# A change to a kernel

A Trainium2 kernel in raw Bass. Each change is traced through the code before it is run; then its result is given, and at the end why.

## The inputs

From the reference program:

~~~python
D_MODEL = 1024
BATCH = 1
SEQ = 256
DEPTH = 1
GRID_W = 64
CTX_LEN = 256
NORM_EPS = 1e-6
ROPE_BASE = 10000.0
MASK_VALUE = -1e30
DA_HEADS = 4
DA_HEAD_DIM = 64
Q_BLOCK = 128
WA_HEADS = 8
WA_KV_HEADS = 2
WA_GROUP = WA_HEADS // WA_KV_HEADS
WA_HEAD_DIM = 64
WINDOW = 128
BAND_BLOCK = WINDOW
QA_COLS = DA_HEADS * 2 * DA_HEAD_DIM
KA_COLS = DA_HEADS * 2 * DA_HEAD_DIM
VA_COLS = DA_HEADS * 2 * DA_HEAD_DIM
QB_COLS = WA_HEADS * WA_HEAD_DIM
KB_COLS = WA_KV_HEADS * WA_HEAD_DIM
VB_COLS = WA_KV_HEADS * WA_HEAD_DIM
IN_COLS = QA_COLS + KA_COLS + VA_COLS + QB_COLS + KB_COLS + VB_COLS
SPLIT_POINTS = [QA_COLS, QA_COLS + KA_COLS, QA_COLS + KA_COLS + VA_COLS,
                QA_COLS + KA_COLS + VA_COLS + QB_COLS,
                QA_COLS + KA_COLS + VA_COLS + QB_COLS + KB_COLS]
DA_OUT = DA_HEADS * 2 * DA_HEAD_DIM
WA_OUT = WA_HEADS * WA_HEAD_DIM
MIX_WIDTH = DA_OUT + WA_OUT
N_EXPERTS = 32
TOP_K = 4
D_EXPERT = 1024
SWIGLU_LIMIT = 7.0
MOBA_HEADS = 8
def setup_inputs(seed=0):
    out = dict(first_inputs(seed))
    for name, value in second_inputs(seed + 1).items():
        if name != "x":
            out[name + "_2"] = value
    return out
def setup_inputs(seed=0):
    import zlib
    import numpy as np
    out = dict(_drawn_inputs(seed))
    spreads = {}
    factors = {'norm1_g': 2.961,
     'lam_k1': 8.0,
     'lam_q2': 8.0,
     'sink': 64.0,
     'b_router': 3.815,
     'b_gate_up': 8.0,
     'b_down': 22.104,
     'norm_mem_2': 3.091,
     'ffn_conv_b_2': 3.446,
     'subln_g': 3.0,
     'swa_sinks_2': 4.478}
    for name, (base, spread) in spreads.items():
        noise = np.random.default_rng([zlib.crc32(name.encode()), seed]).standard_normal(out[name].shape)
        drawn = base * np.exp(spread * noise) if base else spread * noise
        out[name] = __import__('jax').numpy.asarray(drawn.astype(out[name].dtype))
    for name, factor in factors.items():
        out[name] = (out[name] * factor).astype(out[name].dtype)
    return out
~~~

## The kernel

This version passes the check below. Parts that the changes do not touch are left out, as marked.

~~~python
from contextlib import ExitStack
import numpy as np
# ... lines 3 to 8 stand in the diff
ACT = mybir.ActivationFunctionType
AX = mybir.AxisListType
P = 128
D = 1024
KC = D // P
T = 256
TT = T // P
GRID_W = 64
EPS = 1e-6
HD = 64
# ... lines 19 to 22 left out
N_EXPERTS = 32
# ... lines 24 to 27 left out
FFN = 2816
FC = FFN // P
SWIGLU_LIMIT = 7.0
SWIGLU_ALPHA = 1.702
# ... lines 32 to 37 stand in the diff
         ("mix_pre", 8), ("mix_post", 8), ("ffn_pre", 8), ("ffn_post", 8), ("mem_g", 8), ("subln", 1),
         ("conv_w", 132), ("conv_b", 44), ("cvec", 16), ("w_router", 256), ("lam", 256), ("sink", 8),
# ... lines 40 to 45 left out
AT_X = 0
# ... lines 47 to 56 left out
AT_G, AT_LIN, AT_SIGM, AT_U, AT_A, AT_AT, AT_Y = 16384, 16896, 17408, 17920, 18432, 18944, 19456
AT_PICK, AT_GT, AT_LAM = 19968, 20224, 23040
# ... lines 59 to 69 stand in the diff
    with ctx:
        def sb(name, shape, dt=F32):
# ... lines 72 to 80 stand in the diff
        scale2 = sb("scale2", [P, KC])
        csig = sb("csig", [P, 16])
        lamv = sb("lamv", [P, 4])
# ... lines 84 to 89 left out
        rsum = sb("rsum", [P, 2, 2])
# ... lines 91 to 105 left out
        most_i = sb("most_i", [P, 1], I32)
        ps = ctx.enter_context(nc.psum_tensor("ps", [P, 8, 512], F32))
        bias_rows = nc.dram_tensor("bias_rows", [16, 512], F32)
# ... lines 109 to 119 stand in the diff
                return v.rearrange("p (a b c) -> p a b c", a=shape[0], b=shape[1])
            return v
        def slot(u, a):
            return ring[:, u % RING, :].rearrange("p (a n) -> p a n", a=a)
        ident = col("ident")
        cos, sin = col("cos"), col("sin")
        xT = buf(AT_X, KC, T)
# ... lines 127 to 148 left out
        sq_m = buf(AT_PT + 1536, 2, T)
        sq2, sq3, sq4 = buf(AT_SQ2, 2, T), buf(AT_SQ3, 2, T), buf(AT_SQ4, 2, T)
        h, k_me, v_me = buf(AT_H, KC, T), buf(AT_KME, 4, T), buf(AT_VME, TT, 512)
# ... lines 152 to 163 stand in the diff
        small_in, x_in, ctx_in, bucket_in = sem("small_in"), sem("x_in"), sem("ctx_in"), sem("bucket_in")
        slot_full = [sem(f"slot_full{i}") for i in range(RING)]
        ada_mm, moe_units, more_units = sem("ada_mm"), sem("moe_units"), sem("more_units")
# ... lines 167 to 187 left out
        tm_mm, tm_set = sem("tm_mm"), sem("tm_set")
# ... lines 189 to 203 stand in the diff
                self.s_ready, self.sel_ready = sem(pre + "s_ready"), sem(pre + "sel_ready")
# ... lines 205 to 223 left out
        first = [blocks(w_mod, 512 * u, 512) for u in range(4)]
# ... lines 225 to 229 left out
        first += [blocks(w_mod, 512 * u, 512) for u in range(4, 12)]
        U_OUT = len(first)
        first += [blocks(w_out, 512 * u, 512) for u in range(2)]
# ... lines 233 to 257 stand in the diff
        COPIED = [i for i, (n, _) in enumerate(JOBS) if n[0] in "kv"]
# ... lines 259 to 274 left out
        def turn(kind, a, c=0):
# ... lines 276 to 279 left out
        KV_JOBS = (("k", 0, U_KV, 0), ("v", 0, U_KV + 1, 1), ("v", 1, U_KV + 1, 0), ("k", 1, U_KV2, 6))
        def kv_at(a):
# ... lines 282 to 293 stand in the diff
        NORM1, NORM_MEM, NORM2, NORM_FINAL, NORM_PRE, NORM_POST, NORM_FFN, NORM_LAST = range(8)
        def chain(engine, done):
            count = [0]
            def link(ins):
                count[0] += 1
                ins.then_inc(done, 1)
                engine.wait_ge(done, count[0])
            return link
        block = ctx.enter_context(nc.Block())
        freed = [(ada_mm, n + 1) for n in range(4)]
# ... lines 304 to 313 stand in the diff
                if u >= RING:
                    sp.wait_ge(*freed[u - RING])
                sp.dma_start(dst, src).then_inc(slot_full[u % RING], 16)
            gu_rows = w_gu.rearrange("e (k p) n -> e p k n", p=P)
            dn_rows = w_dn.rearrange("e (k p) n -> e p k n", p=P)
            def expert_unit(e, q):
                if q < 4:
                    return slot(U_MOE + q, 2), gu_rows[e, :, 2 * q:2 * q + 2, :]
                return slot(U_MOE + q, 4), dn_rows[e, :, 4 * (q - 4):4 * (q - 4) + 4, :]
            sp.dma_start(xT, io["xT"]).then_inc(x_in, 16)
# ... lines 324 to 330 stand in the diff
                for q in range(UNITS_EXPERT):
                    sp.wait_ge(moe_units, e * UNITS_EXPERT + (q + 1 - RING))
                    sp.dma_start(*expert_unit(e, q)).then_inc(slot_full[(U_MOE + q) % RING], 16)
            sp.wait_ge(most_set, 1)
            count = sp.value_load(most_i[0:1, 0:1], min_val=0, max_val=T)
            with sp.If(count > SLOTS):
                sp.wait_ge(moe_units, UNITS_EXPERT * N_EXPERTS)
                with sp.Fori(0, ROUNDS_MORE) as r:
                    with sp.Fori(0, N_EXPERTS) as e:
                        sp.wait_ge(more_units, r * (UNITS_EXPERT * N_EXPERTS) + e * UNITS_EXPERT + 1)
                        for q in range(UNITS_EXPERT):
# ... lines 342 to 348 stand in the diff
            sp.wait_ge(o_out, 16 * KC)
        def bias_loads(engine, group, landed):
            for qt in range(TT):
                keys, at = P * (qt + 1), P * qt
                for quad in range(4):
                    q_last = P * qt + 32 * quad + 31
                    src = bass.AP(bias_rows, 512 * 8 * group + T - 1 - q_last, [[1, 32], [512, 8], [1, keys]])
                    engine.dma_start(bias[32 * quad:32 * quad + 32, :, at:at + keys], src).then_inc(landed, 16)
# ... lines 357 to 366 left out
        def _(pe):
            def mm(out_, lhsT, rhs, start, stop, **kw):
                return nc.tensor.matmul(out_, lhsT, rhs, start=start, stop=stop, **kw)
# ... lines 370 to 373 left out
            def sum_squares(norm, src, bank, width, k0=0, k1=KC):
                for k in range(k0, k1):
                    pe.wait_ge(sq_set, KC * norm + k + 1)
                    mm(ps[:, bank, 0:width], ones[:], src[:, k % 2, :], k == 0, k == KC - 1).then_inc(sq_used, 1)
# ... lines 378 to 593 left out
            def round_pe(S, r, first):
# ... lines 595 to 614 left out
                with pe.Fori(0, N_EXPERTS // 2) as i:
                    for j in range(2):
# ... lines 617 to 621 left out
                        for n in range(2):
                            for half in range(2):
                                at = 1024 * half + 512 * n
                                mm(ps[SLOTS * half:SLOTS * half + SLOTS, n, :], esel, b_gu[:, at:at + 512], True, False)
                        for q in range(4):
# ... lines 627 to 629 left out
                            for kk in range(2):
                                k = 2 * q + kk
                                for n in range(2):
                                    for half in range(2):
                                        at = 1024 * half + 512 * n
# ... lines 635 to 676 left out
            with if_more(pe):
# ... lines 678 to 712 stand in the diff
            for n in range(C_EARLY):
                project_c(n)
            def scores_c(a):
# ... lines 716 to 722 stand in the diff
                for c in range(heads):
                    half = slice(HD * c, HD * c + HD)
# ... lines 725 to 732 left out
            def turn_c(a):
                kind, j, qt, keys, heads = step_c(a)
                if a >= 1:
                    pe.wait_ge(c_pts, a)
                pe.wait_ge(c_p, a + 1)
                nk = keys // P
# ... lines 739 to 745 stand in the diff
                nk = keys // P
# ... lines 747 to 769 left out
            pe.wait_ge(c_pvs, N_C)
# ... lines 771 to 779 stand in the diff
                    m = 2 * i + c
                    for k in range(4):
                        last = mm(ps[:, n % 2, T * c:T * c + T], w[:, k, P * m:P * m + P], oT[b][:, k, :],
# ... lines 783 to 845 stand in the diff
            A = nc.scalar.activation
            tables = [0]
            def load_table(func):
                at = tables[0]
# ... lines 850 to 896 left out
            def copy_job(n):
# ... lines 898 to 901 left out
                if name in ("ka", "kb"):
                    dst = ka if name == "ka" else kb
# ... lines 904 to 997 left out
            def round_act(S, r):
# ... lines 999 to 1006 left out
                with act.Fori(0, N_EXPERTS // 2) as i:
                    for j in range(2):
# ... lines 1009 to 1017 left out
                        A(aT_e, ps[:, 2, :].rearrange("p (a b) -> p a b", a=4), ACT.Copy).then_inc(S.at_ready, 1)
                        act.wait_ge(S.units, (r * N_EXPERTS + e) * UNITS_EXPERT + (UNITS_EXPERT + S.units0))
                        A(y_e, ps[:, 3, :], ACT.Copy).then_inc(S.y_ready, 1)
                act.wait_ge(S.round_done, r + 1)
            round_act(MAIN, 0)
            act.wait_ge(most_set, 1)
            with act.If(act.value_load(most_i[0:1, 0:1], min_val=0, max_val=T) > SLOTS):
# ... lines 1025 to 1044 stand in the diff
                act.wait_ge(x2_pre, k + 1)
                square(NORM_FINAL, k, sq2[:, k % 2], xT[:, k])
            root(NORM_FINAL)
# ... lines 1048 to 1057 stand in the diff
                    kind, j, qt, keys, heads = step_c(s)
                    nk = keys // P
                    act.wait_ge(c_pt, s + 1)
                    if s >= 2:
                        act.wait_ge(c_pv, s - 1)
                    A(pT_c[s % 2][:, 0:heads, 0:nk, :],
                      ps[:, 2, 0:P * heads * nk].rearrange("p (a b c) -> p a b c", a=heads, b=nk),
                      ACT.Copy).then_inc(c_pts, 1)
                if a < N_C:
                    kind, j, qt, keys, heads = step_c(a)
# ... lines 1068 to 1074 stand in the diff
                          scale=MEM_SCALE if kind == 2 else 1.0, accum_out=esum[:, b, c:c + 1]).then_inc(c_exp, 1)
                    if kind == 1:
                        for c in range(heads):
                            A(esink[:, b, c:c + 1], col("swa_sink")[:, 2 * j + c:2 * j + c + 1], ACT.Exp,
# ... lines 1079 to 1116 stand in the diff
                    act.wait_ge(y_mm, m // 2 + 1)
                square(NORM_LAST, m, sq4[:, m % 2], ps[:, 4 + m // 2, T * (m % 2):T * (m % 2) + T])
            root(NORM_LAST)
        @block.vector
        def _(dve):
# ... lines 1122 to 1138 left out
            V.tensor_scalar(shuf, ps[:, 7, :], 1.0 / D, EPS, ALU.mult, ALU.add).then_inc(ms_set, 1)
            dve.wait_ge(root_set, 1)
            link(V.reciprocal(r1, rope1))
            for k in range(KC):
                V.tensor_tensor(hx[:, k, 0:T], xT[:, k], r1[:, 0:T], ALU.mult)
# ... lines 1144 to 1152 stand in the diff
                return V.scalar_tensor_tensor(dst, src, g, rinv, ALU.mult, ALU.mult)
            def ada_columns(n, bank):
# ... lines 1155 to 1173 left out
            def rope(n):
# ... lines 1175 to 1178 left out
                if name in ("qa", "qb"):
                    w, dst = 2 * T, (qa if name == "qa" else qb)[:, 2 * i:2 * i + 2]
                else:
                    w, dst = T, (ka if name == "ka" else kb)[:, i:i + 1, 0:T]
# ... lines 1183 to 1350 left out
            for m in range(KC):
                V.scalar_tensor_tensor(xT[:, m], ps[:, 4 + m // 2, T * (m % 2):T * (m % 2) + T], modcol[:, 40 + m, 0:1],
                                       xT[:, m], ALU.mult, ALU.add).then_inc(x2_pre, 1)
# ... lines 1354 to 1362 stand in the diff
                banks = ps[:, 4 + 2 * b:4 + 2 * b + heads, 0:keys]
# ... lines 1364 to 1376 left out
                V.tensor_scalar(negm[:, b, 0:heads], mx[:, b, 0:heads], -MEM_SCALE if kind == 2 else -1.0, None,
                                ALU.mult).then_inc(c_max, 1)
            def normalise_c(s):
                kind, j, qt, keys, heads = step_c(s)
# ... lines 1381 to 1383 left out
                if kind == 1:
                    dve.wait_ge(c_sink, 2 * (s - 7))
# ... lines 1386 to 1401 stand in the diff
                chunks = slice(2 * i, 2 * i + 2)
                dve.wait_ge(br_mm, n + 1)
                src = ps[:, n % 2, :].rearrange("p (a b) -> p a b", a=2)
                if b == 0:
                    V.scalar_tensor_tensor(merged[:, chunks], gate[b][:, chunks], 1.0, src, ALU.add,
                                           ALU.mult).then_inc(br_used, 1)
                else:
                    V.scalar_tensor_tensor(part[n % 2], gate[b][:, chunks], 1.0, src, ALU.add,
                                           ALU.mult).then_inc(br_used, 1)
                    dve.wait_ge(br_used, n + 1)
# ... lines 1412 to 1430 stand in the diff
                    for tap, late in ((1, 1), (0, 2)):
                        for c in range(2):
                            ch = FC * two + 2 * n + c
                            src = ps[:, 2 * (n % 2) + two, T * c:T * c + T]
                            if tap:
                                dve.wait_ge(tap2_set, 4 * n + 2 * two + 2)
                            last = V.scalar_tensor_tensor(u[:, c, late:T], src[:, 0:T - late],
                                                          col("conv_w")[:, 44 * tap + ch:44 * tap + ch + 1], u[:, c, late:T],
                                                          ALU.mult, ALU.add)
                        if tap:
# ... lines 1441 to 1449 stand in the diff
                if k < KC:
                    times(y[:, k], ps[:, 4 + k // 2, T * (k % 2):T * (k % 2) + T],
                          col("ffn_post")[:, k:k + 1]).then_inc(y_set, 1)
                if k >= 1:
                    dve.wait_ge(y_set, k)
                    V.tensor_tensor(xT[:, k - 1], xT[:, k - 1], y[:, k - 1], ALU.add).then_inc(o_set, 1)
# ... lines 1456 to 1461 left out
def shape_constants():
    f = np.float32
    p = np.arange(P)
    tok = np.arange(T)
# ... lines 1466 to 1479 left out
    half = NUM_BUCKETS // 2
# ... lines 1481 to 1494 left out
    for name, src in (("b_mod", "b_mod"), ("norm1_g", "norm1_g"), ("norm2_g", "norm2_g"), ("final_g", "final_g"),
                      ("mix_pre", "norm_mix_pre_2"), ("mix_post", "norm_mix_post_2"), ("ffn_pre", "norm_ffn_pre_2"),
                      ("ffn_post", "norm_ffn_post_2"), ("mem_g", "norm_mem_2"), ("subln", "subln_g"),
                      ("conv_w", "ffn_conv_w_2"), ("conv_b", "ffn_conv_b_2")):
# ... lines 1499 to 1502 left out
    for name, src in (("sink", "sink"), ("swa_sink", "swa_sinks_2"), ("b_router", "b_router")):
# ... lines 1504 to 1524 left out
~~~

## The check

Each version is built for the chip and then run in the instruction-level simulator with its race detector on. The run must end, and the outputs must be finite and agree with the reference within bounds. A version can fail by a data race, a semaphore race, a deadlock, NaN or inf, wrong values, a read of memory that it has not written, or a refusal by the build. The simulator fills memory that was never written with NaN and refuses most reads of bytes that still belong to an earlier tile. The race detector takes semaphore waits and drains, with what follows from them, as order. Queue order serves between TensorE's matmuls and transposes, except in the row-tile case below; on another engine it does not order a compute instruction's write after an earlier compute instruction's read, whatever the distance. It also counts as data races, when nothing orders them, two engines on one PSUM bank and 32-partition quadrant, reads included; two matmuls from different row tiles of one tiling mode into one bank and quadrant; and two Pool instructions in which different Q7 cores both read or both write the same 16 partitions, the cores being counted from each operand's start partition. A wait on an engine's compute instruction covers its earlier compute instructions. Most reads of SBUF or PSUM bytes last written under another tensor's name are refused, padding included.

## Change 1, to the kernel above

~~~diff
--- before.py
+++ after.py
@@ -3,6 +3,7 @@
 import concourse.bass as bass
 from concourse import mybir
 F32 = mybir.dt.float32
+F32R = mybir.dt.float32r
 I32 = mybir.dt.int32
 U32 = mybir.dt.uint32
 ALU = mybir.AluOpType
@@ -32,6 +33,9 @@
 NUM_BUCKETS = 32
 RING = 6
 SLOT = 4096
+RING2 = RING - 1
+PART = 1024
+HI_PARTS = SLOT // PART
 UNITS_EXPERT = 6
 SMALL = [("ident", 128), ("tri", 128), ("cos", T), ("sin", T), ("wmask", 2 * P), ("iota_slot", 128),
          ("iota_expert", 32), ("b_mod", 48), ("norm1_g", 8), ("norm2_g", 8), ("final_g", 8),
@@ -59,11 +63,10 @@
 AT_SQ2 = 24320
 AT_H, AT_QMB, AT_KMB = 2048, 6144, 7168
 AT_VMB, AT_VSW, AT_KSW, AT_QSW, AT_QME = 13312, 14336, 14592, 15104, 16128
-AT_S2, AT_E2, AT_P2, AT_PT2, AT_OMB = 17152, 18176, 19200, 20224, 21248
-AT_OSW, AT_OME = 6144, 7168
+AT_S2, AT_E2, AT_PT2, AT_HI = 17152, 18176, 19200, 20224
 AT_GMB, AT_GSW, AT_GME = 8192, 22272, 10240
 AT_MERGED, AT_MIX, AT_SQ3 = 13312, 15360, 17408
-AT_FT, AT_UB, AT_GELU, AT_SQ4 = 4096, 9728, 11776, 12288
+AT_FT, AT_UB, AT_GELU, AT_SQ4, AT_FHI = 4096, 9728, 11776, 12288, 13312
 ARENA = 25088
 def build(nc, io, out):
     ctx = ExitStack()
@@ -72,9 +75,13 @@
             return ctx.enter_context(nc.sbuf_tensor(name, shape, dt))
         def sem(name):
             return ctx.enter_context(nc.semaphore(name))
-        ring = sb("ring", [P, RING, SLOT])
+        with nc.sbuf_tensor("ring", [P, RING, SLOT], F32) as ring:
+            pass
+        ring_r = sb("ring_r", [P, RING, SLOT], F32R)
+        with nc.sbuf_tensor("arena", [P, ARENA], F32) as arena:
+            pass
+        arena_r = sb("arena_r", [P, ARENA], F32R)
         small = sb("small", [P, SMALL_N])
-        arena = sb("arena", [P, ARENA])
         ones = sb("ones", [P, P])
         modcol = sb("modcol", [P, 48, 2])
         scale1 = sb("scale1", [P, KC, 2])
@@ -109,11 +116,11 @@
         def col(name):
             at, width = SMALL_AT[name]
             return small[:, at:at + width]
-        def buf(at, *shape):
+        def buf(at, *shape, of=arena):
             n = 1
             for s in shape:
                 n *= s
-            v = arena[:, at:at + n]
+            v = of[:, at:at + n]
             if len(shape) == 2:
                 return v.rearrange("p (a b) -> p a b", a=shape[0])
             if len(shape) == 3:
@@ -152,12 +159,15 @@
         q_mb, k_mb, v_mb = buf(AT_QMB, 4, T), buf(AT_KMB, 4, T), buf(AT_VMB, TT, 512)
         q_sw, k_sw, v_sw = buf(AT_QSW, 4, T), buf(AT_KSW, 2, T), buf(AT_VSW, TT, P)
         q_me = buf(AT_QME, 4, T)
-        s_c, e_c, p_c = buf(AT_S2, 2, 2, T), buf(AT_E2, 2, 2, T), buf(AT_P2, 2, 2, T)
+        s_c, e_c = buf(AT_S2, 2, 2, T), buf(AT_E2, 2, 2, T)
         pT_c = [buf(AT_PT2 + 512 * b, 2, 2, P) for b in range(2)]
-        oT = [buf(AT_OMB, 4, T), buf(AT_OSW, 4, T), buf(AT_OME, 4, T)]
+        oT = [q_mb, q_sw, q_me]
         gate = [buf(AT_GMB, KC, T), buf(AT_GSW, KC, T), buf(AT_GME, KC, T)]
         merged, mix = buf(AT_MERGED, KC, T), buf(AT_MIX, KC, T)
         fT = buf(AT_FT, FC, T)
+        x_hi, h_lo = buf(AT_HI, KC, T, of=arena_r), buf(AT_H, KC, T, of=arena_r)
+        merged_lo = buf(AT_MERGED, KC, T, of=arena_r)
+        f_hi, f_lo = buf(AT_FHI, FC, T, of=arena_r), buf(AT_FT, FC, T, of=arena_r)
         u_gate = [buf(AT_UB + 1024 * b, 2, T) for b in range(2)]
         u_val = [buf(AT_UB + 1024 * b + 512, 2, T) for b in range(2)]
         gelu = buf(AT_GELU, 2, T)
@@ -189,15 +199,18 @@
         rank_mm, rank_set, most_set = sem("rank_mm"), sem("rank_set"), sem("most_set")
         gt_mm, gt_set, mem_set = sem("gt_mm"), sem("gt_set"), sem("mem_set")
         x2_pre, x2_set, h_set = sem("x2_pre"), sem("x2_set"), sem("h_set")
-        c_mm, c_act = sem("c_mm"), sem("c_act")
+        w_hi_set, w_lo_set, part_mm, c_act = sem("w_hi_set"), sem("w_lo_set"), sem("part_mm"), sem("c_act")
+        h_hi_set, h_lo_set = sem("h_hi_set"), sem("h_lo_set")
+        mg_hi_set, mg_lo_set, f_hi_set, f_lo_set = (sem("mg_hi_set"), sem("mg_lo_set"), sem("f_hi_set"),
+                                                    sem("f_lo_set"))
         kv_mm, kv_act = sem("kv_mm"), sem("kv_act")
         c_sc, c_max, c_exp, c_sink, c_p = sem("c_sc"), sem("c_max"), sem("c_exp"), sem("c_sink"), sem("c_p")
         c_pt, c_pts, c_pv, c_pvs = sem("c_pt"), sem("c_pts"), sem("c_pv"), sem("c_pvs")
         br_mm, br_used, mg_set = sem("br_mm"), sem("br_used"), sem("mg_set")
-        mix_mm, mix_set, x3_set, h2_set = sem("mix_mm"), sem("mix_set"), sem("x3_set"), sem("h2_set")
-        up_mm, tap2_set, conv_set, gelu_set, f_set = (sem("up_mm"), sem("tap2_set"), sem("conv_set"),
+        mix_set, x3_set = sem("mix_set"), sem("x3_set")
+        tap2_set, conv_set, gelu_set, f_set = (sem("tap2_set"), sem("conv_set"),
                                                       sem("gelu_set"), sem("f_set"))
-        dn_mm, y_mm, y_set, o_set, o_out = sem("dn_mm"), sem("y_mm"), sem("y_set"), sem("o_set"), sem("o_out")
+        y_mm, y_set, o_set, o_out = sem("y_mm"), sem("y_set"), sem("o_set"), sem("o_out")
         class MoeSems:
             def __init__(self, pre):
                 self.gather_mm, self.x_ready = sem(pre + "gather_mm"), sem(pre + "x_ready")
@@ -233,25 +246,27 @@
         U_KV2 = len(first)
         first += [blocks(w_kv, 256, 256)]
         U_MOE = len(first)
-        U_C = U_MOE + UNITS_EXPERT * N_EXPERTS
-        V_IN = U_C
+        V_IN = 0
         second = [blocks(w_in2, 512 * u, 512) for u in range(4)] + [blocks(w_in2, 2048, 256)]
         second += [blocks(w_in2, 2304 + 512 * u, 512) for u in range(7)]
-        V_BR = U_C + len(second)
+        V_BR = len(second)
         second += [rows(io[n][0], 0, 4) for n in ("w_branch_moba_2", "w_branch_swa_2", "w_branch_mem_2")]
-        V_OUT = U_C + len(second)
+        V_OUT = len(second)
         second += [blocks(w_out2, 512 * u, 512) for u in range(2)]
-        V_UP = U_C + len(second)
+        V_UP = len(second)
         second += [blocks(w_up, 512 * u, 512) for u in range(FC // 2)]
-        V_DN = U_C + len(second)
+        V_DN = len(second)
         second += [rows(w_down2, 4 * u, min(4, FC - 4 * u)) for u in range((FC + 3) // 4)]
-        def unit_dst(u, src):
+        def unit_dst(index, src):
             n = 1
             for s in src.shape[1:]:
                 n *= s
-            return ring[:, u % RING, 0:n].rearrange("p (k n) -> p k n", k=src.shape[1])
+            return ring[:, index, 0:n].rearrange("p (k n) -> p k n", k=src.shape[1])
         def filled(u):
             return 16 * (u // RING + 1)
+        def filled_c(c):
+            before = len(range(c % RING2, U_MOE + UNITS_EXPERT * N_EXPERTS, RING))
+            return 16 * (before + c // RING2 + 1)
         JOBS = ([("qa", 0), ("qa", 1)] + [("ka", i) for i in range(4)] + [("va", i) for i in range(4)]
                 + [("qb", 0), ("qb", 1), ("kb", 0), ("kb", 1), ("vb", 0)])
         ROPED = [i for i, (n, _) in enumerate(JOBS) if n[0] in "qk"]
@@ -282,12 +297,34 @@
             return a - KV_STEP if KV_STEP <= a < ADA_STEP else None
         def ada_at(a):
             return 4 + a - ADA_STEP if ADA_STEP <= a < ADA_STEP + 8 else None
-        C_JOBS = ([("qmb", 0), ("qmb", 1), ("kmb", 0), ("kmb", 1),
-                   ("vmb", 0), ("vmb", 1), ("qsw", 0), ("qsw", 1), ("ksw", 0), ("vsw", 0), ("qme", 0), ("qme", 1)]
-                  + [("gate", i) for i in range(12)])
+        C_JOBS = ([("qmb", 0), ("qmb", 1), ("kmb", 0), ("kmb", 1), ("vmb", 0), ("vmb", 1), ("qsw", 0), ("qsw", 1),
+                   ("kvsw", 0), ("qme", 0), ("qme", 1)] + [("gate", i) for i in range(12)])
         C_EARLY, N_C = 6, 24
         def c_filler(a):
-            return C_EARLY + a if a < 14 else (C_EARLY + a - 2 if 16 <= a < 20 else None)
+            return C_EARLY + a if a < 13 else (C_EARLY + a - 3 if 16 <= a < 20 else None)
+        C_UNIT = {"qmb": 0, "kmb": 1, "vmb": 2, "qsw": 3, "kvsw": 4, "qme": 5}
+        PARTS = []
+        for name, i in C_JOBS:
+            u = V_IN + (C_UNIT[name] if name != "gate" else 6 + i // 2)
+            PARTS += [(u, 2 * P if name == "kvsw" else 512, 2 * (i % 2) + c) for c in range(2)]
+        J_OUT = len(PARTS) // 2
+        PARTS += [(V_OUT + m // 4, 512, m % 4) for m in range(KC)]
+        J_UP = len(PARTS) // 2
+        PARTS += [(V_UP + n, 512, m) for n in range(FC // 2) for m in range(4)]
+        J_DN = len(PARTS) // 2
+        PARTS += [(V_DN + f // 4, None, f % 4) for f in range(FC)]
+        N_JOBS = len(PARTS) // 2
+        def part_of(n, of):
+            c, width, i = PARTS[n]
+            v = of[:, c % RING2, :]
+            if width is None:
+                return v[:, PART * i:PART * i + PART].rearrange("p (k n) -> p k n", k=KC)
+            return v[:, 0:KC * width].rearrange("p (k n) -> p k n", k=KC)[:, :, P * i:P * i + P]
+        def part_hi(n):
+            at = PART * (n % HI_PARTS)
+            return ring_r[:, RING2, at:at + PART].rearrange("p (k n) -> p k n", k=KC)
+        def done(j):
+            return 2 * j + 2
         def step_c(a):
             kind, j, qt = a // 8, a % 8 // 2, a % 2
             return kind, j, qt, (T if kind == 2 else P * (qt + 1)), (1 if kind == 2 else 2)
@@ -304,10 +341,9 @@
         freed += [(proj_mm, 2), (proj_mm, 6), (proj_mm, 10), (proj_mm, 12), (proj_mm, 15)]
         freed += [(kv_mm, 1), (kv_mm, 3)]
         freed += [(ada_mm, n + 1) for n in range(4, 12)] + [(out_mm, 2), (out_mm, 4), (kv_mm, 4)]
-        freed += [(moe_units, n + 1) for n in range(UNITS_EXPERT * N_EXPERTS)]
-        freed += [(c_mm, 2 * n + 2) for n in range(12)]
-        freed += [(br_mm, 4 * n + 4) for n in range(3)] + [(mix_mm, 2), (mix_mm, 4)]
-        freed += [(up_mm, 2 * n + 2) for n in range(FC // 2)] + [(dn_mm, n + 1) for n in range((FC + 3) // 4)]
+        freed_c = [(br_mm, 4 * (c - V_BR) + 4) if V_BR <= c < V_OUT
+                   else (part_mm, 1 + max(n for n, part in enumerate(PARTS) if part[0] == c))
+                   for c in range(len(second))]
         @block.sync
         def _(sp):
             def load(u, dst, src):
@@ -324,7 +360,7 @@
             sp.dma_start(hx[:, :, T:2 * T], io["ctxT"]).then_inc(ctx_in, 16)
             sp.dma_start(memT, io["memT"]).then_inc(mem_in, 16)
             for u, src in enumerate(first):
-                load(u, unit_dst(u, src), src)
+                load(u, unit_dst(u % RING, src), src)
             for q in range(UNITS_EXPERT):
                 load(U_MOE + q, *expert_unit(0, q))
             with sp.Fori(1, N_EXPERTS) as e:
@@ -342,7 +378,12 @@
                             sp.dma_start(*expert_unit(e, q)).then_inc(more_full[(U_MOE + q) % RING], 16)
                 sp.wait_ge(more_units, ROUNDS_MORE * UNITS_EXPERT * N_EXPERTS + 1)
             for c, src in enumerate(second):
-                load(U_C + c, unit_dst(U_C + c, src), src)
+                at = c % RING2
+                if c < RING2:
+                    sp.wait_ge(moe_units, UNITS_EXPERT * (N_EXPERTS - 1) + (at - U_MOE) % RING + 1)
+                else:
+                    sp.wait_ge(*freed_c[c - RING2])
+                sp.dma_start(unit_dst(at, src), src).then_inc(slot_full[at], 16)
             for k in range(KC):
                 sp.wait_ge(o_set, k + 1)
                 sp.dma_start(out[:, k, :], xT[:, k, :]).then_inc(o_out, 16)
@@ -678,35 +719,41 @@
                 pe.sem_inc(more_units, 1)
                 with pe.Fori(0, ROUNDS_MORE) as r:
                     round_pe(MORE, r, None)
-            C_UNIT = {"qmb": (V_IN, 0), "kmb": (V_IN + 1, 0), "vmb": (V_IN + 2, 0),
-                      "qsw": (V_IN + 3, 0), "ksw": (V_IN + 4, 0), "vsw": (V_IN + 4, P), "qme": (V_IN + 5, 0)}
-            def project_c(n):
-                name, i = C_JOBS[n]
-                u, c0 = C_UNIT[name] if name != "gate" else (V_IN + 6 + i // 2, 0)
-                m0 = 2 * (i % 2)
-                w = ring[:, u % RING, 0:2048].rearrange("p (k n) -> p k n", k=KC) if u == V_IN + 4 else slot(u, KC)
-                pe.wait_ge(slot_full[u % RING], filled(u))
-                if n >= 2:
-                    pe.wait_ge(c_act, n - 1)
-                src = h
+            def split_product(o, hi, lo, x_hi_, x_lo_, first, last):
+                mm(o, hi, x_hi_, first, False, skip_group_check=True)
+                mm(o, hi, x_lo_, False, False, skip_group_check=True)
+                return mm(o, lo, x_hi_, False, last, skip_group_check=True)
+            def columns(n, o, hi, lo):
+                w_hi, w_lo = part_hi(n), part_of(n, ring_r)
+                pe.wait_ge(w_lo_set, n + 1)
+                for k in range(KC):
+                    if n == 0:
+                        pe.wait_ge(h_lo_set, k + 1)
+                    if n == 2 * J_UP:
+                        pe.wait_ge(h_lo_set, KC + k + 1)
+                    last = split_product(o, w_hi[:, k, :], w_lo[:, k, :], hi[:, k, :], lo[:, k, :], k == 0, k == KC - 1)
+                last.then_inc(part_mm, 1)
+            def rows_of(n, o, hi, lo):
+                w_hi, w_lo = part_hi(n), part_of(n, ring_r)
+                pe.wait_ge(w_lo_set, n + 1)
+                for t in range(TT):
+                    tok = slice(P * t, P * t + P)
+                    for k in range(KC):
+                        last = split_product(o[:, t], hi[:, k, tok], lo[:, k, tok], w_hi[:, k, :], w_lo[:, k, :], k == 0,
+                                             k == KC - 1)
+                last.then_inc(part_mm, 1)
+            def project_c(j):
+                name, i = C_JOBS[j]
+                if j >= 2:
+                    pe.wait_ge(c_act, j - 1)
                 for c in range(2):
-                    o = ps[:, n % 2, T * c:T * c + T]
-                    for k in range(KC):
-                        if n == 0 and c == 0:
-                            pe.wait_ge(h_set, k + 1)
-                        if name == "ksw":
-                            for half in range(2):
-                                last = mm(ps[HD * half:HD * half + HD, n % 2, T * c:T * c + T],
-                                          w[:, k, HD * c:HD * c + HD], src[:, k, :], k == 0, k == KC - 1)
-                        elif name == "vsw":
-                            last = mm(ps[:, n % 2, P * c:P * c + P], src[:, k, P * c:P * c + P], w[:, k, P:2 * P],
-                                      k == 0, k == KC - 1)
-                        elif name == "vmb":
-                            if c == 0:
-                                last = mm(ps[:, n % 2, :], src[:, k, P * i:P * i + P], w[:, k, :], k == 0, k == KC - 1)
-                        else:
-                            last = mm(o, w[:, k, P * (m0 + c):P * (m0 + c) + P], src[:, k, :], k == 0, k == KC - 1)
-                last.then_inc(c_mm, 1)
+                    n = 2 * j + c
+                    if name == "vmb":
+                        rows_of(n, ps[:, j % 2, :].rearrange("p (c t n) -> p c t n", c=2, t=TT)[:, c], x_hi, h_lo)
+                    elif name == "kvsw" and c:
+                        rows_of(n, ps[:, j % 2, T:2 * T].rearrange("p (t n) -> p t n", t=TT), x_hi, h_lo)
+                    else:
+                        columns(n, ps[:, j % 2, T * c:T * c + T], x_hi, h_lo)
             sum_squares(NORM_FINAL, sq2, 2, T)
             pe.wait_ge(ms_set, NORM_FINAL + 1)
             sum_squares(NORM_PRE, sq2, 2, T)
@@ -716,7 +763,7 @@
                 kind, j, qt, keys, heads = step_c(a)
                 b = a % 2
                 if a % 8 == 0:
-                    pe.wait_ge(c_act, (C_EARLY, C_EARLY + 4, C_EARLY + 6)[kind])
+                    pe.wait_ge(c_act, (C_EARLY, C_EARLY + 3, C_EARLY + 5)[kind])
                 if a >= 2:
                     pe.wait_ge(c_exp, sum(step_c(s)[4] for s in range(a - 1)))
                 queries = slice(P * qt, P * qt + P)
@@ -739,7 +786,7 @@
                 for c in range(heads):
                     for kt in range(nk):
                         at = P * (nk * c + kt)
-                        last = nc.tensor.transpose(ps[:, 2, at:at + P], p_c[:, a % 2, c, P * kt:P * kt + P], ident)
+                        last = nc.tensor.transpose(ps[:, 2, at:at + P], e_c[:, a % 2, c, P * kt:P * kt + P], ident)
                 last.then_inc(c_pt, 1)
             def values_c(a):
                 kind, j, qt, keys, heads = step_c(a)
@@ -771,9 +818,8 @@
             pe.wait_ge(c_act, len(C_JOBS))
             for n in range(12):
                 b, i = n // 4, n % 4
-                u = V_BR + b
-                w = slot(u, 4)
-                pe.wait_ge(slot_full[u % RING], filled(u))
+                w = ring[:, (V_BR + b) % RING2, :].rearrange("p (k n) -> p k n", k=4)
+                pe.wait_ge(slot_full[(V_BR + b) % RING2], filled_c(V_BR + b))
                 if n >= 2:
                     pe.wait_ge(br_used, n - 1)
                 for c in range(2):
@@ -783,63 +829,44 @@
                                   k == 0, k == 3)
                 last.then_inc(br_mm, 1)
             for n in range(4):
-                u = V_OUT + n // 2
-                w = slot(u, KC)
-                pe.wait_ge(slot_full[u % RING], filled(u))
                 if n == 0:
                     pe.wait_ge(br_used, 12)
-                    pe.wait_ge(mg_set, 8)
+                    pe.wait_ge(mg_lo_set, 4)
                 if n >= 2:
                     pe.wait_ge(mix_set, n - 1)
                 for c in range(2):
-                    m = 2 * (n % 2) + c
-                    for k in range(KC):
-                        last = mm(ps[:, n % 2, T * c:T * c + T], w[:, k, P * m:P * m + P], merged[:, k, :],
-                                  k == 0, k == KC - 1)
-                last.then_inc(mix_mm, 1)
+                    columns(2 * (J_OUT + n) + c, ps[:, n % 2, T * c:T * c + T], x_hi, merged_lo)
             sum_squares(NORM_POST, sq3, 2, T)
             pe.wait_ge(ms_set, NORM_POST + 1)
             sum_squares(NORM_FFN, sq3, 2, T)
             pe.wait_ge(ms_set, NORM_FFN + 1)
             for n in range(FC // 2):
-                u = V_UP + n
-                w = ring[:, u % RING, :].rearrange("p (k two n) -> p k two n", k=KC, two=2)
-                pe.wait_ge(slot_full[u % RING], filled(u))
                 if n >= 2:
                     pe.wait_ge(conv_set, 2 * (n - 1))
                 for two in range(2):
                     for c in range(2):
-                        for k in range(KC):
-                            if n == 0 and two == 0 and c == 0:
-                                pe.wait_ge(h2_set, k + 1)
-                            last = mm(ps[:, 2 * (n % 2) + two, T * c:T * c + T], w[:, k, two, P * c:P * c + P],
-                                      h[:, k, :], k == 0, k == KC - 1)
-                    last.then_inc(up_mm, 1)
-            for n in range((FC + 3) // 4):
-                u = V_DN + n
-                nk = min(4, FC - 4 * n)
-                w = ring[:, u % RING, 0:nk * D].rearrange("p (k n) -> p k n", k=nk)
-                pe.wait_ge(slot_full[u % RING], filled(u))
-                pe.wait_ge(f_set, min(2 * n + 2, FC // 2))
-                def down(m, kk):
-                    f = 4 * n + kk
-                    return mm(ps[:, 4 + m // 2, T * (m % 2):T * (m % 2) + T], w[:, kk, P * m:P * m + P], fT[:, f, :],
-                              f == 0 and m % 2 == 0, f == FC - 1, skip_group_check=True)
-                if n < FC // 4:
-                    for kk in range(nk):
-                        for m in range(KC):
-                            last = down(m, kk)
-                    last.then_inc(dn_mm, 1)
-                else:
-                    for m in range(KC):
-                        for kk in range(nk):
-                            last = down(m, kk)
-                        if m % 2:
-                            last.then_inc(y_mm, 1)
-                        if m == 1:
-                            pe.wait_ge(conv_set, FC)
-                        if m > 1 and m % 2:
-                            sum_squares(NORM_LAST, sq4, 0, T, m - 3, m - 1)
+                        columns(2 * (J_UP + 2 * n + two) + c, ps[:, 2 * (n % 2) + two, T * c:T * c + T], x_hi, h_lo)
+            def down(f, m):
+                n = 2 * J_DN + f
+                return split_product(ps[:, 4 + m // 2, T * (m % 2):T * (m % 2) + T], part_hi(n)[:, m, :],
+                                     part_of(n, ring_r)[:, m, :], f_hi[:, f, :], f_lo[:, f, :], f == 0 and m % 2 == 0,
+                                     f == FC - 1)
+            for f in range(FC - 2):
+                pe.wait_ge(w_lo_set, 2 * J_DN + f + 1)
+                pe.wait_ge(f_lo_set, f // 2 + 1)
+                for m in range(KC):
+                    last = down(f, m)
+                last.then_inc(part_mm, 1)
+            pe.wait_ge(w_lo_set, 2 * N_JOBS)
+            pe.wait_ge(f_lo_set, FC // 2)
+            pe.wait_ge(conv_set, FC)
+            for m in range(KC):
+                for f in (FC - 2, FC - 1):
+                    last = down(f, m)
+                if m % 2:
+                    last.then_inc(y_mm, 1)
+                if m > 1 and m % 2:
+                    sum_squares(NORM_LAST, sq4, 0, T, m - 3, m - 1)
             sum_squares(NORM_LAST, sq4, 0, T, KC - 2, KC)
         @block.scalar
         def _(act):
@@ -1025,20 +1052,30 @@
                 with act.Fori(0, ROUNDS_MORE) as r:
                     round_act(MORE, r)
             load_table(ACT.Sqrt)
+            def split_hi(j):
+                for n in (2 * j, 2 * j + 1):
+                    act.wait_ge(slot_full[PARTS[n][0] % RING2], filled_c(PARTS[n][0]))
+                    if n >= HI_PARTS:
+                        act.wait_ge(part_mm, n - HI_PARTS + 1)
+                    A(part_hi(n), part_of(n, ring), ACT.Copy).then_inc(w_hi_set, 1)
             def copy_c(n):
                 name, i = C_JOBS[n]
-                act.wait_ge(c_mm, n + 1)
+                act.wait_ge(part_mm, done(n))
                 src = ps[:, n % 2, :]
                 pair = src.rearrange("p (a b) -> p a b", a=2)
                 if name == "gate":
                     A(gate[i // 4][:, 2 * (i % 4):2 * (i % 4) + 2], pair, ACT.Tanh, scale=0.5).then_inc(c_act, 1)
                     return
-                if name == "vsw":
-                    dst, src = v_sw, ps[:, n % 2, 0:2 * P].rearrange("p (a b) -> p a b", a=2)
-                elif name[0] == "v":
-                    dst = v_mb[:, i]
+                if name == "kvsw":
+                    for kv in range(2):
+                        for half in range(2):
+                            A(k_sw[HD * half:HD * half + HD, kv], ps[HD * kv:HD * kv + HD, n % 2, 0:T], ACT.Copy)
+                    dst, src = v_sw, ps[:, n % 2, T:2 * T].rearrange("p (a b) -> p a b", a=2)
+                elif name == "vmb":
+                    dst = v_mb[:, :, 2 * P * i:2 * P * i + 2 * P].rearrange("p t (c n) -> p c t n", c=2)
+                    src = src.rearrange("p (c t n) -> p c t n", c=2, t=TT)
                 else:
-                    to = {"qmb": q_mb, "kmb": k_mb, "qsw": q_sw, "ksw": k_sw, "qme": q_me}[name]
+                    to = {"qmb": q_mb, "kmb": k_mb, "qsw": q_sw, "qme": q_me}[name]
                     dst, src = to[:, 2 * i:2 * i + 2], pair
                 A(dst, src, ACT.Copy).then_inc(c_act, 1)
             for k in range(KC):
@@ -1048,10 +1085,16 @@
             for k in range(KC):
                 act.wait_ge(x2_set, k + 1)
                 square(NORM_PRE, k, sq2[:, k % 2], xT[:, k])
+            split_hi(0)
             root(NORM_PRE)
             load_table(ACT.Exp)
+            for k in range(KC):
+                act.wait_ge(h_set, k + 1)
+                A(x_hi[:, k], h[:, k], ACT.Copy).then_inc(h_hi_set, 1)
+            split_hi(1)
             for n in range(C_EARLY):
                 copy_c(n)
+                split_hi(n + 2)
             for a in range(N_C + 2):
                 if 1 <= a <= N_C:
                     s = a - 1
@@ -1068,7 +1111,7 @@
                     b = a % 2
                     act.wait_ge(c_max, a + 1)
                     if a >= 2:
-                        act.wait_ge(c_p, a - 1)
+                        act.wait_ge(c_pt, a - 1)
                     for c in range(heads):
                         src = s_c[:, b, c, 0:keys] if kind < 2 else ps[:, 4 + 2 * b, 0:keys]
                         A(e_c[:, b, c, 0:keys], src, ACT.Exp, bias=negm[:, b, c:c + 1],
@@ -1079,38 +1122,57 @@
                               bias=negm[:, b, c:c + 1]).then_inc(c_sink, 1)
                 if c_filler(a) is not None:
                     copy_c(c_filler(a))
+                    split_hi(c_filler(a) + 2)
                 if a >= 2:
                     kind, j, qt, keys, heads = step_c(a - 2)
                     act.wait_ge(c_pv, a - 1)
                     A(oT[kind][:, j, P * qt:P * qt + P], ps[:, 3, 0:P], ACT.Copy).then_inc(c_pvs, 1)
             load_table(ACT.Sqrt)
+            for i in range(4):
+                act.wait_ge(mg_set, 4 + i + 1)
+                A(x_hi[:, 2 * i:2 * i + 2], merged[:, 2 * i:2 * i + 2], ACT.Copy).then_inc(mg_hi_set, 1)
             for n in range(4):
-                act.wait_ge(mix_mm, n + 1)
+                act.wait_ge(part_mm, done(J_OUT + n))
                 A(mix[:, 2 * n:2 * n + 2], ps[:, n % 2, :].rearrange("p (a b) -> p a b", a=2),
                   ACT.Copy, scale=0.5).then_inc(mix_set, 1)
+                if n < 3:
+                    split_hi(J_OUT + n + 2)
             for k in range(KC):
                 act.wait_ge(mix_set, k // 2 + 1)
                 square(NORM_POST, k, sq3[:, k % 2], mix[:, k])
             root(NORM_POST)
+            split_hi(J_UP + 1)
             for k in range(KC):
                 act.wait_ge(x3_set, k + 1)
                 square(NORM_FFN, k, sq3[:, k % 2], xT[:, k])
             root(NORM_FFN)
             load_table(ACT.Gelu_apprx_tanh)
+            for k in range(KC):
+                act.wait_ge(h_set, KC + k + 1)
+                A(x_hi[:, k], h[:, k], ACT.Copy).then_inc(h_hi_set, 1)
+            def hidden_hi(n):
+                act.wait_ge(f_set, n + 1)
+                A(f_hi[:, 2 * n:2 * n + 2], fT[:, 2 * n:2 * n + 2], ACT.Copy).then_inc(f_hi_set, 1)
             for n in range(FC // 2):
                 if n >= 2:
                     act.wait_ge(f_set, n - 1)
                 for two in range(2):
-                    act.wait_ge(up_mm, 2 * n + two + 1)
+                    act.wait_ge(part_mm, done(J_UP + 2 * n + two))
                     for c in range(2):
                         ch = FC * two + 2 * n + c
                         A((u_gate, u_val)[two][n % 2][:, c], ps[:, 2 * (n % 2) + two, T * c:T * c + T], ACT.Identity,
                           bias=col("conv_b")[:, ch:ch + 1],
                           scale=col("conv_w")[:, 88 + ch:89 + ch]).then_inc(tap2_set, 1)
+                    split_hi(J_UP + 2 * n + two + 2)
                 act.wait_ge(conv_set, 2 * n + 1)
                 if n >= 1:
                     act.wait_ge(f_set, n)
                 A(gelu, u_gate[n % 2], ACT.Gelu_apprx_tanh).then_inc(gelu_set, 1)
+                if n >= 1:
+                    hidden_hi(n - 1)
+            hidden_hi(FC // 2 - 1)
+            for j in range(J_DN + 2, N_JOBS):
+                split_hi(j)
             load_table(ACT.Sqrt)
             for m in range(KC):
                 if m % 2 == 0:
@@ -1144,9 +1206,11 @@
                 last = V.tensor_tensor(hx[:, k, T:2 * T], hx[:, k, T:2 * T], r1[:, T:2 * T], ALU.mult)
             link(last)
             rinv = nrm[:, 0]
-            def inverse_rms(norm, bank):
+            def inverse_rms(norm, bank, meanwhile=None):
                 dve.wait_ge(sq_used, KC * (norm + 1))
                 V.tensor_scalar(nrm[:, 0], ps[:, bank, 0:T], 1.0 / D, EPS, ALU.mult, ALU.add).then_inc(ms_set, 1)
+                if meanwhile is not None:
+                    meanwhile()
                 dve.wait_ge(root_set, norm + 1)
                 link(V.reciprocal(rinv, nrm[:, 1]))
             def times(dst, src, g):
@@ -1354,9 +1418,24 @@
             inverse_rms(NORM_FINAL, 2)
             for k in range(KC):
                 times(xT[:, k], xT[:, k], col("final_g")[:, k:k + 1]).then_inc(x2_set, 1)
-            inverse_rms(NORM_PRE, 2)
-            for k in range(KC):
-                times(h[:, k], xT[:, k], col("mix_pre")[:, k:k + 1]).then_inc(h_set, 1)
+            def split_lo(j):
+                for n in (2 * j, 2 * j + 1):
+                    dve.wait_ge(w_hi_set, n + 1)
+                    V.tensor_tensor(part_of(n, ring_r), part_of(n, ring), part_hi(n).bitcast(F32),
+                                    ALU.subtract).then_inc(w_lo_set, 1)
+            def normed_parts(g, before):
+                for k in range(KC + 2):
+                    if k < KC:
+                        times(h[:, k], xT[:, k], col(g)[:, k:k + 1]).then_inc(h_set, 1)
+                    if k >= 2:
+                        dve.wait_ge(h_hi_set, before + k - 1)
+                        V.tensor_tensor(h_lo[:, k - 2], h[:, k - 2], x_hi[:, k - 2].bitcast(F32),
+                                        ALU.subtract).then_inc(h_lo_set, 1)
+            inverse_rms(NORM_PRE, 2, lambda: split_lo(0))
+            normed_parts("mix_pre", 0)
+            split_lo(1)
+            for n in range(C_EARLY):
+                split_lo(n + 2)
             def maxima_c(a):
                 kind, j, qt, keys, heads = step_c(a)
                 b = a % 2
@@ -1386,16 +1465,16 @@
                     link(V.tensor_tensor(tot[:], esum[:, b], esink[:, b], ALU.add))
                     total = tot[:]
                 link(V.reciprocal(rsum[:, b, 0:heads], total))
-                if s >= 2:
-                    dve.wait_ge(c_pt, s - 1)
                 for c in range(heads):
-                    last = V.tensor_scalar(p_c[:, b, c, 0:keys], e_c[:, b, c, 0:keys], rsum[:, b, c:c + 1], None, ALU.mult)
+                    last = V.tensor_scalar(e_c[:, b, c, 0:keys], e_c[:, b, c, 0:keys], rsum[:, b, c:c + 1], None, ALU.mult)
                 last.then_inc(c_p, 1)
             for a in range(N_C + 1):
                 if a >= 1:
                     normalise_c(a - 1)
                 if a < N_C:
                     maxima_c(a)
+                if c_filler(a) is not None:
+                    split_lo(c_filler(a) + 2)
             part = [buf(AT_E2 + 512 * b, 2, T) for b in range(2)]
             for n in range(12):
                 b, i = n // 4, n % 4
@@ -1412,19 +1491,28 @@
                     if b == 2:
                         dve.wait_ge(mg_set, n - 7)
                     V.tensor_tensor(merged[:, chunks], merged[:, chunks], part[n % 2], ALU.add).then_inc(mg_set, 1)
-            inverse_rms(NORM_POST, 2)
+            for i in range(4):
+                dve.wait_ge(mg_hi_set, i + 1)
+                V.tensor_tensor(merged_lo[:, 2 * i:2 * i + 2], merged[:, 2 * i:2 * i + 2],
+                                x_hi[:, 2 * i:2 * i + 2].bitcast(F32), ALU.subtract).then_inc(mg_lo_set, 1)
+            for n in range(3):
+                split_lo(J_OUT + n + 2)
+            inverse_rms(NORM_POST, 2, None)
             for k in range(KC):
                 last = times(mix[:, k], mix[:, k], col("mix_post")[:, k:k + 1])
             link(last)
             for k in range(KC):
                 V.tensor_tensor(xT[:, k], xT[:, k], mix[:, k], ALU.add).then_inc(x3_set, 1)
-            inverse_rms(NORM_FFN, 2)
-            for k in range(KC):
-                times(h[:, k], xT[:, k], col("ffn_pre")[:, k:k + 1]).then_inc(h2_set, 1)
+            inverse_rms(NORM_FFN, 2, lambda: split_lo(J_UP + 1))
+            normed_parts("ffn_pre", KC)
             def product(n):
                 dve.wait_ge(gelu_set, n + 1)
                 dve.wait_ge(conv_set, 2 * n + 2)
                 V.tensor_tensor(fT[:, 2 * n:2 * n + 2], gelu, u_val[n % 2], ALU.mult).then_inc(f_set, 1)
+            def hidden_lo(n):
+                dve.wait_ge(f_hi_set, n + 1)
+                V.tensor_tensor(f_lo[:, 2 * n:2 * n + 2], fT[:, 2 * n:2 * n + 2],
+                                f_hi[:, 2 * n:2 * n + 2].bitcast(F32), ALU.subtract).then_inc(f_lo_set, 1)
             for n in range(FC // 2):
                 for two in range(2):
                     u = (u_gate, u_val)[two][n % 2]
@@ -1441,9 +1529,16 @@
                             link(last)
                         else:
                             last.then_inc(conv_set, 1)
+                    split_lo(J_UP + 2 * n + two + 2)
                 if n >= 1:
                     product(n - 1)
+                if n >= 2:
+                    hidden_lo(n - 2)
             product(FC // 2 - 1)
+            hidden_lo(FC // 2 - 2)
+            hidden_lo(FC // 2 - 1)
+            for j in range(J_DN + 2, N_JOBS):
+                split_lo(j)
             inverse_rms(NORM_LAST, 0)
             y = buf(AT_UB, KC, T)
             for k in range(KC + 1):
~~~

### Trace

1. Hunks in order.
- F32R is added. RING2 = 5, PART = 1024 and HI_PARTS = 4 are new.
- Arena offsets: P2, OMB, OSW and OME are gone. PT2 = 19200, HI = 20224, FHI = 13312.
- ring/ring_r and arena/arena_r are pairs over the same bytes.
- `oT = [q_mb, q_sw, q_me]`; p_c is dropped. x_hi, h_lo, merged_lo, f_hi and f_lo are views of arena_r.
- Semaphores: c_mm, mix_mm, up_mm, dn_mm and h2_set are replaced by part_mm and the hi/lo sets.
- Second-phase units are numbered from 0 over five slots. PARTS, filled_c and freed_c are new.
- sync: new load waits. PE: three-product matmuls in banks 0-3, and 4-7 for down.
- scalar: split_hi, the x_hi and f_hi copies, k_sw duplicated by copies. vector: split_lo, normed_parts, in-place e_c, merged_lo, hidden_lo.

2. Slots and counts. `second` has 12 + 3 + 2 + 11 + 6 = 34 units: V_BR = 12, V_OUT = 15, V_UP = 17, V_DN = 28. For c < 5 the load waits for moe_units 186 + (at - U_MOE) % 6 + 1, the last expert's unit in that slot. For c = 17 (slot 2) it waits `(br_mm, 4)`, the last use of unit 12. For c = 33 it waits freed_c[28], whose last part is f = 3. filled_c counts the earlier units of the same slot plus c // 5 + 1. The counts agree.

3. Does the hi buffer in slot 5 get overwritten early? C_JOBS has 23 jobs, so J_OUT = 23, J_UP = 27, J_DN = 49, N_JOBS = 60. Part 0 lands in slot 5 after scalar's x2_pre wait, which lies behind the expert matmuls. Part n reuses the quarter of part n - 4 after `act.wait_ge(part_mm, n - HI_PARTS + 1)`. PE had waited for w_lo_set there, so vector's read is covered too. The last part, 119, needs part_mm 116; down reaches 118 from f = 0..19. That wait can be met.

4. Can the split chain deadlock? Start: split_hi(0) precedes root(NORM_PRE), and vector runs split_lo(0) after ms_set, so both proceed. Middle: filler a = 12 copies job 18 and splits job 20; a = 16 projects job 19, split at a = 11. Job 23 is split after copy 21, and its unit 15 needs part_mm 42 while 44 has been reached. Up stage at n: split_lo(J_UP + 2n + 2) needs the scalar split that follows the tap copies of the same n, then product(n - 1), then hidden_lo(n - 2), whose hi copy was made in scalar's iteration n - 1. No cycle appears in the printed lines. The PE attention loop is left out, so its exact order is not printed.

5. Names and operands. DMA writes `ring`; scalar and vector read `ring`; vector writes `ring_r`; PE reads `ring_r`. Branch weights are written and read as `ring`. h is read by scalar before h_lo replaces it, through `dve.wait_ge(h_hi_set, before + k - 1)`. The subtraction is in place, element over element. Every split matmul has both operands float32r and 128 output partitions. In down, `f == 0 and m % 2 == 0` clears the bank once, and the odd half then overwrites because its bits are clear, as the Trainium skill's PSUM page says. No refusal is visible.

6. kvsw and vmb. K occupies bank columns 0:256 with kv0 on partitions 0-63 and kv1 on 64-127, and four copies duplicate each into both halves of k_sw. V uses 256:512 as (t n). The vmb destination (c t n) matches the columns 128(2i + c). The values are right.

7. In-place e_c. Exp at step a waits `c_pt >= a - 1`, the transpose of step a - 2, which read the same b. That transpose followed c_p, so vector's in-place write is ordered as well. The dropped c_pt wait guarded only p_c, now gone.

8. oT over the queries, within attention. scalar writes oT[kind][:, j, qt] after c_pv >= a - 1, and the scores of that step, the readers of that query piece, come earlier on PE. This closes for the attention loop. The buffers must then live until the branch products, so their spans need listing: oT[0] = 6144..7168, oT[1] = AT_QSW = 15104..16128, oT[2] = 16128..17152.

9. What is written during the branch products? Vector writes `merged[:, chunks]`, with merged = 13312..15360. Chunk 7 starts at 13312 + 7 * 256 = 15104 and ends at 15360. Chunk 0 of oT[1] is 15104..15360. These are the same bytes. In the old layout oT[1] was at 6144, oT[2] at 7168 and oT[0] at 21248, all clear of merged.

10. Is the write ordered after the reads? Branch n = 0..3 is b = 0. At n = 3, i = 3, chunks = 6:8, vector waits only `dve.wait_ge(br_mm, n + 1)` = 4 and writes merged[:, 6:8]. PE at n = 4 reads `oT[b][:, k, :]` with b = 1, k = 0, after slot_full and `pe.wait_ge(br_used, n - 1)` = 3. The write at n = 3 is increment 4 of br_used, so PE's n = 4 read does not wait for it, and the write waits only for br_mm 4, before the n = 4 product. Neither side waits for the other: an unordered read and write of SBUF columns 15104..15360. PE at n = 5 waits br_used >= 4, so it certainly reads merged data in place of attention output; n = 5..7 are then wrong on every schedule. The n = 4 pair comes first, and slot_full for unit 13 does not order it: that unit was loaded behind freed_c[8], a part_mm count.

11. Other overlaps, briefly. mix (15360..17408) is written by scalar only after J_OUT products, behind all the branch reads. x_hi (20224..22272) is rewritten with merged after mg_set >= 5, when PE has finished the gate projections. f_hi (13312..18944) is written after f_set, when merged_lo, mix, sq3 and part have been consumed. part (18176..19200) touches no oT. merged itself reaches only oT[1] chunk 0.

12. Weighing. The split machinery, slot counts and waits hold where printed. The fault is the reuse of q_sw as oT[1] under the last chunk of merged. The unordered pair is present on every run, and it is met before any output comparison could show the wrong values that also follow. The forecast is a data race reported between vector's write of merged chunk 7 and PE's read of the sliding-window attention output.

Verdict before the run: it fails with a data race (chance of passing: 4 in 100).

### Result

The version failed with a data race.

~~~text
RaceCondition: Single-core race (core 0)
WRITE(arena) without proper synchronization with prior op READ(arena) which is PE instruction #4842, but this WRITE is only synchronized with PE instructions through #4837.
Prior Instruction I-3800 :  PE Matmult out=[dt.float32@ps_set+256:[[4096, 128], [1, 256]]] in=[dt.float32@arena_set+15104:[[25088, 128], [1, 256]], dt.float32@ring_set+12416:[[24576, 128], [1, 128]]] start_tensor_calc=True stop_tensor_calc=False tile_size=(128, 128) tile_position=(0, 0) 
Current Instruction I-8450 : DVE TensorScalarPtr wait:S[br_mm]>=4 out=[dt.float32@arena_set+14848:[[25088, 128], [1, 512]]] in=[dt.float32@arena_set+9728:[[25088, 128], [1, 512]], 1, dt.float32@ps_set+512:[[4096, 128], [1, 512]]] op0=AluOpType.add reverse0=False op1=AluOpType.mult reverse1=False apply_transpose=False is_tensor_scalar_addr=False is_scalar_tensor_tensor=True is_tensor_tensor_scan=False negate_second_output=False  update:S[br_used]++1
~~~

## Trying a fix

Steps 9 and 10 found it: I-8450 is vector's last moba chunk pair, written at 14848..15360 behind `br_mm` 4, and I-3800 is PE's read of `oT[1]` at 15104. The repair can keep `oT[1]` clear of `merged`; `k_mb`, 7168..8192, is dead after kind 0.

~~~diff
--- before.py
+++ after.py
@@ -162,5 +162,5 @@
         s_c, e_c = buf(AT_S2, 2, 2, T), buf(AT_E2, 2, 2, T)
         pT_c = [buf(AT_PT2 + 512 * b, 2, 2, P) for b in range(2)]
-        oT = [q_mb, q_sw, q_me]
+        oT = [q_mb, k_mb, q_me]
         gate = [buf(AT_GMB, KC, T), buf(AT_GSW, KC, T), buf(AT_GME, KC, T)]
         merged, mix = buf(AT_MERGED, KC, T), buf(AT_MIX, KC, T)
~~~

Scalar first writes `oT[1]` after `c_pv` reaches 9, behind all kind 0 scores that read `k_mb`. The range 7168..8192 then meets no printed write until `fT`, well after the branch products. The arena total is unchanged and no wait is added. The left-out attention lines and offsets are a small risk; the larger one is a second fault in the output, up or down stages, which the first failure hid. Their printed counts close. Chance of passing: 83 in 100.

The patched version passed the check.

The run confirms that the patched version passes the simulator's check (it was not run on a chip). The patch cures the fault by moving `oT[1]` off `merged`, which also keeps the inputs of n = 5 to 7 intact, and it adds no wait. It gives up one part of the change: the sliding-window output no longer lies over its own queries. That only kind 0 scores read `k_mb` rests partly on left-out score lines.

## Why change 1 failed

The rule is the check's: only semaphore waits and drains, with what follows from them, order vector's write against an earlier PE read. In the earlier kernel the same merged write was safe because `AT_OSW` was 6144, clear of merged. The change kept `AT_MERGED` and put the output over the queries.

A chip would be harmed (not run): PE's n = 5 waits for br_used >= 4 and so reads merged values as attention output.

The trace in hindsight. The forecast was right. Steps 8 to 10 decided it: the oT spans, the shared columns, and two waits that order neither side. The message names this pair, with the c = 1 matmul of n = 4 as the read.

Step 3 rests partly on left-out lines for what precedes x2_pre; step 4 says so of the PE attention loop. Step 8 rests on left-out score lines for which query piece is read. The failing run shows nothing of the later stages, but the patched version keeps the split chain, slot reuse and in-place e_c, and its pass closes them for the simulator. The wrong inputs at n = 5 to 7 never showed in a run of their own.

To carry over. When a change moves a result into a buffer whose old contents are dead, list the result's new address span against every buffer written until its last read, since a neighbour that was harmless to the old contents may be written within the longer life.
